# A change to a kernel

A Trainium2 kernel in raw Bass. Each change is traced through the code before it is run; then its result is given, and at the end why.

## The inputs

From the reference program:

~~~python
D_MODEL = 1024
BATCH = 1
SEQ = 256
DEPTH = 1
D_MIX = D_MODEL
CONV_WIDTH = D_MIX // 2
CONV_GROUPS = 8
CONV_K = 3
DN_WIDTH = D_MIX - CONV_WIDTH
DN_HEADS = 4
DN_HEAD_DIM = DN_WIDTH // DN_HEADS
DN_CONV_K = 4
DN_CHUNK = 64
IN_COLS = 3 * CONV_WIDTH + 4 * DN_WIDTH + 2 * DN_HEADS
MEM_LEN = 256
X_HEADS = 4
X_HEAD_DIM = D_MODEL // X_HEADS
PEER_HEADS = 8
PEER_KEYS = 128
PEER_EXPERTS = PEER_KEYS * PEER_KEYS
PEER_TOPK = 16
PEER_QDIM = 128
PEER_HALF = PEER_QDIM // 2
PEER_BLOCK = 128
EPS = 1e-6
DEPTH_2 = 2
GRID_W = 64
CTX_LEN = 256
N_MIXERS = 4
MIX_CONV = 0
MIX_POOL = 1
MIX_MLA = 2
MIX_CHUNK = 3
BRANCH = D_MODEL
CONV_WIDTH_2 = 31
POOL_WINDOWS = (2, 4, 8, 16)
POOL_GROUP = BRANCH // len(POOL_WINDOWS)
MLA_HEADS = D_MODEL // 128
MLA_NOPE = 128
MLA_ROPE = 64
MLA_V = 128
MLA_Q_RANK = 3 * D_MODEL // 8
MLA_KV_RANK = D_MODEL // 4
MLA_KVC = MLA_KV_RANK + MLA_ROPE
MLA_SCALE = (MLA_NOPE + MLA_ROPE) ** -0.5
ROPE_THETA = 10000.0
Q_BLOCK = 128
CHUNK = 128
def setup_inputs(seed=0):
    out = dict(first_inputs(seed))
    for name, value in second_inputs(seed + 1).items():
        if name != "x":
            out[name + "_2"] = value
    return out
def setup_inputs(seed=0):
    import zlib
    import numpy as np
    out = dict(_drawn_inputs(seed))
    spreads = {}
    factors = {'dn_norm': 5.277,
     'norm_x': 8.0,
     'norm_mem': 8.0,
     'norm_ffn': 15.006,
     'norm_final': 2.884,
     'norm_g_2': 3.661,
     'b_mod_2': 6.945,
     'cv_db_2': 8.0,
     'cv_ln_g_2': 7.356,
     'cv_ln_b_2': 33.805,
     'pl_scale_2': 6.447}
    for name, (base, spread) in spreads.items():
        noise = np.random.default_rng([zlib.crc32(name.encode()), seed]).standard_normal(out[name].shape)
        drawn = base * np.exp(spread * noise) if base else spread * noise
        out[name] = jnp.asarray(drawn.astype(out[name].dtype))
    for name, factor in factors.items():
        out[name] = (out[name] * factor).astype(out[name].dtype)
    return out
~~~

## The kernel

This version passes the check below. Parts that the changes do not touch are left out, as marked.

~~~python
from contextlib import ExitStack
import concourse.bass as bass
from concourse import mybir
F32 = mybir.dt.float32
U32 = mybir.dt.uint32
ALU = mybir.AluOpType
ACT = mybir.ActivationFunctionType
AX_X = mybir.AxisListType.X
P = 128
D = 1024
S = 256
KB = D // P
TT = S // P
# ... lines 14 to 18 left out
LOWEST = -3.0e38
COLS = {}
_n = 0
# ... lines 22 to 28 stand in the diff
CONST = {}
_n = 0
for _name, _w in (("ones", P), ("eps", 1), ("one", 1), ("iota16", 16), ("ident", P), ("upto", P), ("whole", P),
# ... lines 32 to 34 left out
NCONST = _n
NCONST_KEPT = CONST["count_inv"][0]
# ... lines 37 to 45 left out
LOADS = [(t, u) for t in range(TT) for u in CHAIN_UNITS[t]] + [(2, u) for u in LAST_UNITS]
# ... lines 47 to 52 left out
PAIRS = [(t, f"{u}{h}") for t in range(TT) for u in CHAIN_UNITS[t] for h in (("a", "b") if u.startswith("mem") else ("",))]
# ... lines 54 to 63 left out
for _i, _n in enumerate([f"{u}{g}" for u in ("c", "h", "z") for g in range(4)]
                        + [f"{u}{h}{g}" for u in ("mem_k0", "mem_k1", "mem_v0") for h in "ab" for g in range(4)]):
    FILLS[0].setdefault(FILL_FROM + _i // 2, []).append((_n[:-1], int(_n[-1])))
for _i, _n in enumerate([f"mem_v1{h}{g}" for h in "ab" for g in range(4)]):
    FILLS[0].setdefault(35 + _i // 2, []).append((_n[:-1], int(_n[-1])))
for _i, _n in enumerate([f"{u}{g}" for u in ("c", "h", "z") for g in range(4)]):
# ... lines 70 to 79 stand in the diff
               + ["intraT", "u", "wT"])
TILES = []
for _t in range(TT):
# ... lines 83 to 89 left out
G = 32
GROUPS = S // G
ROUNDS = 2 * GROUPS
# ... lines 93 to 97 left out
PER_TILE = SLOTS // TT
AUX = ["rep0.0", "rep0.1"]
for _q in range(GROUPS):
    AUX += ([f"back{_q - 1}"] if _q else []) + (["h3.0"] if _q == GROUPS // 2 else [])
    AUX += [f"rep{_q + 1}.{i}" for i in range(2)] if _q + 1 < GROUPS else []
AUX += [f"back{GROUPS - 1}", "h3.1"]
# ... lines 104 to 113 left out
for _s in range(64, 64 + 48):
    ROUTE_STEPS[_s] = [(10 + (_s - 64) // 8, 2 * ((_s - 64) % 8) + i) for i in range(2)]
CHAIN_STEPS = 53
# ... lines 117 to 123 stand in the diff
        sems = {}
        def sem(name):
            if name not in sems:
                sems[name] = ctx.enter_context(nc.semaphore(name))
            return sems[name]
        hA = sb("hA", [P, KB, S])
        xn = sb("xn", [P, KB, S])
        rinv = sb("rinv", [P, 1, S])
        wring = sb("wring", [P, W_SLOTS, KB, 512])
        cols = sb("cols", [P, NCOLS])
        const = sb("const", [P, NCONST_KEPT])
        small_w = sb("small_w", [P, KB, 8])
        modc = sb("modc", [P, 48])
        gmod = sb("gmod", [P, 2, KB])
# ... lines 138 to 144 stand in the diff
        hc_halo = sb("hc_halo", [P, 4, 2])
        dots = sb("dots", [P, 2, BATCH])
        gel = sb("gel", [P, 2, BATCH])
        arena = sb("arena", [P, 34308])
        ps = ctx.enter_context(nc.psum_tensor("ps", [P, 8, 512], F32))
        def col(name, i=0, n=1):
            return cols[:, COLS[name][0] + i:COLS[name][0] + i + n]
        def cst(name):
            return const[:, CONST[name][0]:CONST[name][0] + CONST[name][1]]
        ident, ones = cst("ident"), cst("ones")
        def area(first, n):
            return arena[:, first:first + n]
        def blocks(ap, b):
            return ap.rearrange("p (b t) -> p b t", b=b)
        def heads(first):
            return blocks(area(first, 512), NH)
        def flat(ap):
            return ap.rearrange("p a b -> p (a b)")
        def tokens(t):
            return slice(t * P, (t + 1) * P)
# ... lines 165 to 171 stand in the diff
        aq = blocks(area(R, 1024), KB)
# ... lines 173 to 178 stand in the diff
        qkv = blocks(area(M, 1536), 12)
        sq = blocks(area(M, 1024), KB)
        zT, oT = blocks(area(M, 512), 4), blocks(area(M + 1024, 512), 4)
        qkv_pad = area(M + 1536, 12 * 131).rearrange("p (b t) -> p b t", b=12)
        yT = blocks(area(M + 1536, 1024), KB)
        hc_pad = area(M + 2560, 4 * 130).rearrange("p (b t) -> p b t", b=4)
        M2 = M + 1536 + 12 * 131
        bT = blocks(area(M2, 512), 4)
        S_st = blocks(area(M2 + 512, 512), NH)
        norm2 = area(M2 + 1024, 1024)
        cT, o_norm = blocks(norm2[:, 0:512], 4), norm2[:, 512:1024]
        h3s = norm2[:, 0:512].rearrange("p (t i n) -> p t i n", t=2, i=2)
        M3 = M2 + 2048
        mem_kT = blocks(area(M3, 2048), KB)
        mem_v = area(M3 + 2048, 2048).rearrange("p (m n) -> p m n", m=2)
# ... lines 194 to 200 stand in the diff
        diag = area(M5 + 1888, 128).rearrange("p (s j b) -> p s j b", s=2, j=BATCH)
        hot = spare[:, 0:512].rearrange("p (s j a) -> p s j a", s=2, j=TOPK)
        cand, scr = spare[:, 0:256], spare[:, 256:512]
# ... lines 204 to 211 left out
        hB = blocks(area(12288, 2048), KB)
        ypad = area(0, 8 * 286).rearrange("p (b t) -> p b t", b=KB)
        sgb = blocks(area(2304, 512), 2)
        odd_taps = area(2816, S)
        products = [area(3072 + S * i, S) for i in range(PRODUCTS)]
        yc, gT, ycn = (blocks(area(5120 + 2048 * i, 2048), KB) for i in range(3))
        vpad = area(14336, 8 * 272).rearrange("p (b t) -> p b t", b=KB)
        win = [area(16512 + 544 * i, 544).rearrange("p (b t) -> p b t", b=2) for i in range(4)]
        pooled = blocks(area(18944, 2048), KB)
        count_inv = area(20992, 1024)
        sq_all = blocks(area(M3, 2048), KB)
        rms, root1, both = (area(M3 + 2048 + S * i, S).unsqueeze(1) for i in range(3))
        counts = {}
        def post(ins, name):
            counts[name] = counts.get(name, 0) + 1
            ins.then_inc(sem(name), 1)
            return counts[name]
        def signal(eng, name, n=1):
            counts[name] = counts.get(name, 0) + n
            eng.sem_inc(sem(name), n)
        def did(eng, ins, name):
            n = post(ins, name)
            eng.wait_ge(sem(name), n)
            return n
        def need(eng, name, n=1):
            eng.wait_ge(sem(name), n)
        def tile_bank(name):
            return 4 + TILE_NO[name] % TILE_BANKS
        def tile_ps(name):
            return ps[:, tile_bank(name), :]
        def tile_heads(name):
            return blocks(tile_ps(name), NH)
# ... lines 244 to 250 left out
        def pair_ps(t, name):
            return ps[:, PAIR_NO[t, name] % PAIR_BANKS, :]
# ... lines 253 to 258 left out
        def last_ps(p):
            return ps[:, p % LAST_BANKS, :]
# ... lines 261 to 265 left out
        aux_ps = ps[:, 2, :]
# ... lines 267 to 270 left out
            eng.wait_ge(sem("aux_free"), AUX_NO[name] + 1)
        def acc_ps(q):
            return ps[:, 7 if q % 2 else 3, 0:256]
# ... lines 274 to 283 stand in the diff
                if (t, u) == (2, "cv_ab2"):
                    sp.wait_ge(sem("chain_done"), TT)
                    sp.dma_start(count_inv, const_d[:, NCONST_KEPT:]).then_inc(sem("count_in"), 16)
                    sp.wait_ge(sem("row_free6"), GATHERS // RING)
                    sp.wait_ge(sem("row_free7"), GATHERS // RING)
                elif before and before[-1][0] == 2:
                    sp.wait_ge(sem("last_pairs"), FIRST_LAST[before[-1][1]] + LAST_PAIRS[before[-1][1]])
                elif before:
                    b, v = before[-1]
                    sp.wait_ge(sem("pairs"), PAIR_NO[b, v + "b" if v.startswith("mem") else v] + 1)
                if u == "grp":
                    sp.dma_start(wring[:, slot, 0:4, :].rearrange("p k n -> p (k n)"), grp_d).then_inc(sem(f"w_in{slot}"), 16)
                else:
# ... lines 297 to 323 stand in the diff
                    pool.wait_ge(sem("routed"), n // TOPK + 1)
                if n >= RING:
                    pool.wait_ge(sem(f"row_free{b}"), n // RING)
                pool.indirect_dma_start(ring[b], None, uv_d, bass.IndirectOffsetOnAxis(ap=idx[:, n:n + 1], axis=0)
                                        ).then_inc(sem(f"row_in{b}"), 16)
            for i, b in enumerate(CONV_POOL):
                for tap in range(1, CV_TAPS):
# ... lines 331 to 334 left out
                    post(pool.tensor_tensor(yc[:, b], products[(n - 1) % PRODUCTS] if tap == 1 else yc[:, b], products[n % PRODUCTS], ALU.add), "conv_sum")
# ... lines 336 to 338 left out
        def _(pe):
# ... lines 340 to 374 left out
            def quarter(t, name, g):
# ... lines 376 to 379 left out
                if name.startswith("mem_k"):
                    if name == "mem_k0a" and g == 0:
                        need(pe, "mem_n", KB)
                    for k in range(4 * (g % 2), 4 * (g % 2) + 4):
                        j = g // 2
                        mm = pe.matmul(out[:, j * S:(j + 1) * S], lhsT=w[:, k, (2 * half + j) * P:(2 * half + j + 1) * P],
                                       rhs=mem_n[:, k, :], start=(k == 0), stop=(k == KB - 1))
                elif memory:
                    for k in range(2 * g, 2 * g + 2):
                        mm = pe.matmul(out, lhsT=mem_n[:, k, half * P:(half + 1) * P], rhs=w[:, k, :],
                                       start=(k == 0), stop=(k == KB - 1))
                else:
                    for k in range(KB):
                        mm = pe.matmul(out[:, g * P:(g + 1) * P], lhsT=w[:, k, g * P:(g + 1) * P], rhs=xn[:, k, tokens(t)],
# ... lines 394 to 405 stand in the diff
                    o = out[:, h * P:(h + 1) * P]
                    if transpose:
                        mm = pe.transpose(o, lhs(h), ident)
# ... lines 409 to 412 left out
                if AUX_NO[name]:
                    pe.wait_ge(sem("aux_free"), AUX_NO[name])
            def repeated_tokens(q, i):
# ... lines 416 to 422 stand in the diff
                pe.wait_ge(sem("y_tok"), q + 1)
                aux_begin(f"back{q}")
                for i in range(2):
                    mm = pe.transpose(aux_ps[:, i * P:(i + 1) * P], ysb[q % 2][:, i * P:(i + 1) * P], ident)
                post(mm, "aux")
            def h3_sums(t):
                pe.wait_ge(sem("h3_squares"), t + 1)
                aux_begin(f"h3.{t}")
                for i in range(2):
                    for k in range(KB):
                        weight = gain2[:, k:k + 1].broadcast_to([P, P]) if i else ones
                        mm = pe.matmul(aux_ps[:, i * P:(i + 1) * P], lhsT=weight, rhs=sq[:, k, :], start=(k == 0), stop=(k == KB - 1))
                post(mm, "aux")
            def slot(s):
# ... lines 437 to 439 left out
                for j in range(BATCH):
# ... lines 441 to 443 left out
                    for c in range(4):
                        mm = pe.matmul(acc_ps(q)[G * c:G * (c + 1), :], lhsT=diag[:, s % 2, j, :], rhs=ring[b][:, D + 256 * c:D + 256 * (c + 1)],
                                       start=(p == 0 and j == 0), stop=(p == PER_GROUP - 1 and j == BATCH - 1))
                    mm.then_inc(sem(f"row_free{b}"), 1)
                if p == 2 and q:
                    tokens_back(q - 1)
# ... lines 450 to 457 stand in the diff
                def seg(i, h):
                    return qkv[:, 4 * i + h, :]
                def halves(name, first):
# ... lines 461 to 467 left out
                unit(t, "q", x, step, ready=lambda k: need(pe, "xn", 7 * t + 2) if k == 0 else None,
# ... lines 469 to 487 left out
                pe.matmul(out[:, 0:4], lhsT=cst("upto"), rhs=tiny[:, 8], start=True, stop=True)
                post(pe.matmul(out[:, 4:8], lhsT=cst("whole"), rhs=tiny[:, 8], start=True, stop=True), "tiles")
                four(f"gB.{t}", lambda h: tiny[:, 8, h:h + 1].broadcast_to([P, P]), lambda h: cst("upto"))
# ... lines 491 to 590 left out
                unit(t, "xq0", x, step, ready=halves("xn", 7 * t + 3), between=lambda: sum_channels(f"ss_h1.{t}", sq, P, half_squares))
# ... lines 592 to 629 left out
                unit(t, "pq0", x, step, ready=halves("xn", 7 * t + 5), between=lambda: sum_channels(f"ss_h2.{t}", sq, P, half_squares2))
                def key_scores(r):
                    need(pe, "pq", 2 * t + r + 1)
                    pe.wait_ge(sem("keys_in"), 16 * (t + 1))
                    for half in range(2):
                        rows = slice(64 * half, 64 * half + 64)
                        out = tile_begin(f"scores{r}{half}.{t}")
                        for q in range(4):
                            for h in range(4):
                                mm = pe.matmul(out[G * h:G * (h + 1), q * KEYS:(q + 1) * KEYS], lhsT=pq[rows, 4 * r + h, G * q:G * (q + 1)],
                                               rhs=keys[rows, 4 * r + h, :], start=True, stop=True)
# ... lines 641 to 646 stand in the diff
            at = [0]
# ... lines 648 to 665 stand in the diff
                for u, g in FILLS[1].get(at[0], ()):
                    quarter(1, u, g)
                at[0] += 1
            chain(1, beside)
            for s in range(CHAIN_STEPS, SLOTS):
                slot(s)
            tokens_back(GROUPS - 1)
# ... lines 673 to 693 left out
            for i in range(4):
                last_unit(f"cv_ab{i}", xn, ready=(lambda k: need(pe, "shifted", k + 1)) if i == 0 else None)
            last_unit("cv_g0", xn)
# ... lines 697 to 705 left out
            last_unit("cv_g1", xn, between=lambda: mean_of(range(KB - 1)))
# ... lines 707 to 711 left out
            last_unit("pl_v0", xn, ready=lambda k: need(pe, "shifted", KB + k + 1))
            for n in ("pl_v1", "pl_g0", "pl_g1"):
                last_unit(n, xn)
# ... lines 715 to 729 left out
        def _(act):
            def go(ins, name):
                return did(act, ins, name)
# ... lines 733 to 745 left out
            def gate_exp(r):
                act.wait_ge(sem("gate_arg"), r + 1)
                act.activation(gexp, gexp, ACT.Exp, accum_out=gsum).then_inc(sem("gate_exp"), 1)
            def repeated_tokens(q, i):
                aux_ready(act, f"rep{q}.{i}")
                if q >= 2:
                    need(act, "dots", (q - 1) * 2 * TOPK)
                aux_used_wait(act, act.copy(x_rep[q % 2][:, 512 * i:512 * (i + 1)], aux_ps), f"rep{q}.{i}")
                signal(act, "x_rep")
# ... lines 755 to 759 left out
            def h3_squares(t):
                need(act, "h2y", 4 * (t + 1))
                go(act.activation(sq, hA[:, :, tokens(t)], ACT.Square), "h3_squares")
            def h3_copy(t):
                aux_ready(act, f"h3.{t}")
                aux_used_wait(act, act.copy(h3s[:, t].rearrange("p i n -> p (i n)"), aux_ps[:, 0:256]), f"h3.{t}")
                signal(act, "h3_sums")
            def slot(s):
# ... lines 768 to 770 left out
                if p in (11, 13) and q + 1 < GROUPS:
                    repeated_tokens(q + 1, p // 2 - 5)
                if p == 5 and q == GROUPS // 2:
                    h3_squares(0)
                if p == 8 and q == GROUPS // 2:
# ... lines 776 to 784 left out
            def filled(t, u):
                pair_ready(act, t, u)
                if u == "c":
                    pair_used_wait(act, act.copy(cT, blocks(pair_ps(t, u), 4)), t, u)
                    signal(act, "cT")
                elif u == "z":
                    table(False)
                    pair_used_wait(act, act.activation(zT, blocks(pair_ps(t, u), 4), ACT.Silu), t, u)
                    signal(act, "zT")
                elif u.startswith("mem_k"):
                    b = 4 * int(u[5]) + 2 * "ab".index(u[6])
                    pair_used_wait(act, act.copy(mem_kT[:, b:b + 2, :], blocks(pair_ps(t, u), 2)), t, u)
# ... lines 797 to 801 left out
            def chain(t, step):
                h = hA[:, :, tokens(t)]
# ... lines 804 to 807 left out
                    tile_ready(act, f"{name}.{t}")
                    tile_used_wait(act, act.copy(dst, tile_heads(f"{name}.{t}")), f"{name}.{t}")
                    signal(act, done)
# ... lines 811 to 828 stand in the diff
                step()
                def qkv_in(i):
                    u = "qkv"[i]
# ... lines 832 to 834 left out
                    pair_used_wait(act, act.copy(qkv_pad[:, 4 * i:4 * i + 4, 3:3 + P], blocks(pair_ps(t, u), 4)), t, u)
                    signal(act, "qkv_in")
                def qkv_silu(i):
# ... lines 838 to 840 left out
                    go(act.activation(v, v, ACT.Silu), "qkv_act")
                step()
                qkv_in(0)
                if t == 0:
                    tile_ready(act, "ss_mem.0")
                    inverse_root(tile_ps("ss_mem.0")[:, 0:S], norm2[:, 0:S], 1.0 / D, "rinv_mem", "ss_mem.0")
# ... lines 847 to 854 left out
                for i in range(2):
                    if t == 0 and i == 0:
                        need(act, "mem_n", KB)
                    go(act.activation(blocks(norm2[:, 512 * i:512 * (i + 1)], 4), qkv[:, 4 * i:4 * i + 4, :], ACT.Square), "qk_squares")
# ... lines 859 to 865 left out
                go(act.activation(tiny[:, 2], tiny[:, 1], ACT.Exp, scale=-1.0), "act_step")
                go(act.activation(tiny[:, 5], tiny[:, 4], ACT.Exp, scale=-1.0), "act_step")
                if t == 0:
                    go(act.activation(tiny[:, 6], col("a_log", 0, NH), ACT.Exp), "act_step")
                go(act.activation(tiny[:, 5], tiny[:, 5], ACT.Ln, bias=cst("one")), "ln_z")
                pair_ready(act, t, "b")
                pair_used_wait(act, act.copy(bT, blocks(pair_ps(t, "b"), 4)), t, "b")
# ... lines 873 to 880 left out
                go(act.activation(E, E, ACT.Exp, scale=-1.0), "E")
# ... lines 882 to 911 left out
                act.dma_start(keys, keys_d).then_inc(sem("keys_in"), 16)
# ... lines 913 to 925 left out
                inverse_root(tile_ps(f"ss_h1.{t}")[:, 0:P], rinv[:, 0, tokens(t)], 1.0 / D, "rinv", f"ss_h1.{t}")
                step()
                step()
                for g in range(2):
                    step()
                    need(act, "att_max", 2 * t + g + 1)
                    for i in range(2):
                        h_no = 2 * g + i
                        ins = act.activation(prob[:, h_no], tile_ps(f"att_s{g}.{t}")[:, i * S:(i + 1) * S], ACT.Exp,
                                             bias=tiny[:, 14, h_no:h_no + 1], scale=float(S) ** -0.5, accum_out=tiny[:, 15, h_no:h_no + 1])
# ... lines 936 to 961 left out
                inverse_root(tile_ps(f"ss_h2.{t}")[:, 0:P], rinv[:, 0, tokens(t)], 1.0 / D, "rinv", f"ss_h2.{t}")
# ... lines 963 to 969 left out
                    signal(act, "scores")
                step()
                score_copy(0, 0)
# ... lines 973 to 978 stand in the diff
                step()
                score_copy(1, 0)
                step()
                score_copy(1, 1)
            act.dma_start(const[:, 0:CONST_FIRST], const_d[:, 0:CONST_FIRST]).then_inc(sem("const_in"), 16)
            at = [0]
            def fill():
                for u in FILLED[0].get(at[0], ()):
                    if u != "h":
# ... lines 988 to 995 stand in the diff
                for u in FILLED[1].get(at[0], ()):
                    if u != "h":
                        filled(1, u)
                at[0] += 1
            chain(1, beside)
            for s in range(CHAIN_STEPS, SLOTS):
                slot(s)
            tokens_out(GROUPS - 1)
# ... lines 1004 to 1006 left out
            inverse_root(h3s[:, :, 0], rms[:, 0].rearrange("p (t n) -> p t n", t=TT), 1.0 / D, "last_root")
            need(act, "h3_mean", 1)
            inverse_root(both[:, 0], both[:, 0], 1.0 / D, "last_root")
            def shifted(layer):
                for k in range(KB):
                    need(act, "unshifted", KB * layer + k + 1)
                    last = post(act.activation(xn[:, k], xn[:, k], ACT.Identity, bias=modc[:, 24 * layer + k:24 * layer + k + 1]), "shifted")
                need(act, "shifted", last)
            shifted(0)
            def tap_products(i, first, last):
                b = CONV_POOL[i]
                for tap in range(first, last):
# ... lines 1019 to 1022 left out
                    w = col("cv_dw", 8 * tap + b)
                    x = ypad[:, b, tap:tap + S]
                    if tap == 0:
                        post(act.activation(products[n % PRODUCTS], x, ACT.Identity, scale=w, bias=col("cv_db", b)), "product")
                    else:
                        post(act.activation(products[n % PRODUCTS], x, ACT.Copy, scale=w), "product")
# ... lines 1029 to 1033 left out
            def gate_silu(u, i):
                p = FIRST_LAST[u] + i
                last_ready(act, p)
                last_used_wait(act, act.activation(gT[:, 2 * i:2 * i + 2, :], blocks(last_ps(p), 2), ACT.Silu), p)
                signal(act, "gT")
            def sums_root(name, out, done):
                tile_ready(act, name)
                inverse_root(tile_ps(name)[:, 0:S], out, 1.0 / D, done, name)
            table(False)
            go(act.activation(warm[:], cst("one"), ACT.Sigmoid), "warm")
# ... lines 1044 to 1060 left out
            tile_used_wait(act, act.activation(rms[:, 0], tile_ps("mean")[:, 0:S], ACT.Copy, scale=1.0 / D), "mean")
# ... lines 1062 to 1080 left out
            for i in range(4):
                p = FIRST_LAST["pl_v0"] + i
                last_ready(act, p)
                last_used_wait(act, act.copy(vpad[:, 2 * i:2 * i + 2, 8:8 + S], blocks(last_ps(p), 2)), p)
# ... lines 1085 to 1089 left out
        def _(dve):
            V = nc.vector
            def go(ins, name="dve_step"):
                return did(dve, ins, name)
            B4 = [P, 2, TOPK, TOPK]
            def route(step, r):
# ... lines 1096 to 1119 left out
                elif step == 5:
                    so_far()
                    done(V.tensor_copy(topf, topi))
                    done(V.tensor_tensor(cand.rearrange("p (a b) -> p a b", a=TOPK), topv[:, 0].unsqueeze(2).broadcast_to(B4[:1] + B4[2:]),
                                         topv[:, 1].unsqueeze(1).broadcast_to(B4[:1] + B4[2:]), ALU.add))
# ... lines 1125 to 1134 left out
                elif step == 9:
                    so_far()
                    done(V.max_index(posn[:, 8:16], best[:, 8:16], scr))
                    post(V.tensor_tensor(gexp, best, best[:, 0:1].broadcast_to([P, TOPK]), ALU.subtract), "gate_arg")
# ... lines 1139 to 1145 left out
                elif step == 12:
                    so_far()
                    done(V.tensor_tensor(hot, pabf.unsqueeze(3).broadcast_to(B4),
                                         cst("iota16").unsqueeze(1).unsqueeze(1).broadcast_to(B4), ALU.is_equal))
                elif step == 13:
                    so_far()
                    done(V.tensor_tensor(hot, hot, topf.unsqueeze(2).broadcast_to(B4), ALU.mult))
                    dve.wait_ge(sem("gate_exp"), r + 1)
                    done(V.reciprocal(gsum, gsum))
                elif step == 14:
                    so_far()
                    done(V.tensor_reduce(picked, hot, AX_X, ALU.add))
                    done(V.tensor_tensor(gate[:, r * TOPK:(r + 1) * TOPK], gexp, gsum.broadcast_to([P, TOPK]), ALU.mult))
                elif step == 15:
                    so_far()
                    post(V.scalar_tensor_tensor(out=idx[:, r * TOPK:(r + 1) * TOPK], in0=picked[:, 0],
                                                scalar=float(KEYS), in1=picked[:, 1], op0=ALU.mult, op1=ALU.add), "routed")
            def group_done(q):
                aux_ready(dve, f"back{q}")
                h = hA[:, :, G * q:G * (q + 1)].rearrange("p (j i) t -> p i j t", i=2)
                y = aux_ps[:, 0:256].rearrange("p (i j t) -> p i j t", i=2, j=4)
                go(V.tensor_tensor(h[:, 0], y[:, 0], h[:, 0], ALU.add))
# ... lines 1168 to 1175 stand in the diff
                go(V.tensor_tensor(gain2[:], col("norm_final", 0, KB), col("norm_final", 0, KB), ALU.mult), "gain2")
                go(V.tensor_tensor(gain_both[:], col("norm_final", 0, KB), gmod[:, 0], ALU.mult))
            def slot(s):
                q, p = divmod(s, PER_GROUP)
                if p == 0:
                    need(dve, "x_rep", 2 * (q + 1))
                for j in range(BATCH):
                    n = BATCH * s + j
                    b = n % RING
                    dve.wait_ge(sem(f"row_in{b}"), 16 * (n // RING + 1))
                    post(V.tensor_tensor_reduce(out=ring[b][:, 0:D], in0=ring[b][:, 0:D], in1=x_rep[q % 2], scale=1.0, scalar=0.0,
# ... lines 1187 to 1193 stand in the diff
                dve.wait_ge(sem("gelu"), s + 1)
                if p % 8 == 0:
                    dve.wait_ge(sem("route"), counts["route"])
# ... lines 1197 to 1199 left out
                for j in range(BATCH):
                    n = BATCH * s + j
                    post(V.tensor_scalar(diag[:, s % 2, j], cst("stack"), gel[:, s % 2, j:j + 1], gate[:, n:n + 1],
                                         ALU.mult, ALU.mult), "diag")
            def chain(t, step):
                h, x = hA[:, :, tokens(t)], xn[:, :, tokens(t)]
                r = rinv[:, :, tokens(t)]
                def gained(gain, half=None):
                    k = slice(0, KB) if half is None else slice(4 * half, 4 * half + 4)
                    n = k.stop - k.start
                    go(V.tensor_tensor(x[:, k], h[:, k], col(gain, k.start, n).unsqueeze(2).broadcast_to([P, n, P]), ALU.mult), "xn")
                def rooted(u, dst, done):
                    pair_ready(dve, t, u)
                    pair_used_wait(dve, V.tensor_tensor(dst, blocks(pair_ps(t, u), 4), r.broadcast_to([P, 4, P]), ALU.mult), t, u)
                    signal(dve, done)
                def residual(u, half, gain):
                    k = slice(4 * half, 4 * half + 4)
                    pair_ready(dve, t, u)
                    pair_used_wait(dve, V.tensor_tensor(h[:, k], blocks(pair_ps(t, u), 4), h[:, k], ALU.add), t, u)
                    signal(dve, "resid")
                    gained(gain, half)
                if t == 0:
                    go(V.memset(qkv_pad[:, :, 0:3], 0.0), "pads")
                    dve.wait_ge(sem("cols_in"), 16)
                else:
                    go(V.tensor_copy(qkv_pad[:, :, 0:3], qkv_halo[:]), "pads")
                dve.wait_ge(sem(f"x_in{t}"), 16)
# ... lines 1227 to 1229 left out
                go(V.tensor_tensor(x, x, r.broadcast_to([P, KB, P]), ALU.mult), "xn")
                def qkv_conv(i):
                    need(dve, "qkv_in", 3 * t + i + 1)
                    for b in range(4 * i, 4 * i + 4, 4):
                        for tap in range(DN_TAPS):
                            for k in range(b, b + 4):
                                w = col("dn_conv_w", 12 * tap + k)
# ... lines 1237 to 1239 left out
                                else:
                                    need(dve, "dn_tap", last - 3)
                                    last = post(V.scalar_tensor_tensor(out=qkv[:, k], in0=src, scalar=w, in1=qkv[:, k],
                                                                       op0=ALU.mult, op1=ALU.add), "dn_tap")
# ... lines 1244 to 1249 left out
                if t == 0:
                    dve.wait_ge(sem("mem_in"), 16)
# ... lines 1252 to 1263 left out
                tile_used_wait(dve, V.tensor_tensor(tiny[:, 3], lg[:, 4:8], col("dt_bias", 0, NH), ALU.add), f"logits.{t}")
# ... lines 1265 to 1322 left out
                tile_used_wait(dve, V.tensor_tensor(T_T, tile_heads(f"NT.{t}"), mask("ident"), ALU.add), f"NT.{t}")
# ... lines 1324 to 1373 left out
                for c in (2 * t, 2 * t + 1):
# ... lines 1375 to 1387 left out
                    if c < 3:
                        tile_ready(dve, f"dS{c}")
                        if c:
                            tile_used_wait(dve, V.tensor_tensor(S_st, S_aged, tile_heads(f"dS{c}"), ALU.add), f"dS{c}")
# ... lines 1392 to 1399 left out
                go(V.tensor_tensor(zT, zT, blocks(o_norm, 4), ALU.mult))
                go(V.scalar_tensor_tensor(out=yT[:, 4:8], in0=oT, scalar=col("dn_norm"), in1=zT, op0=ALU.mult, op1=ALU.mult), "y_dn")
# ... lines 1402 to 1411 left out
                def att_scaled(g):
# ... lines 1413 to 1415 left out
                    go(V.tensor_tensor(p2, p2, tiny[:, 15, 2 * g:2 * g + 2].unsqueeze(2).broadcast_to([P, 2, S]), ALU.mult), "prob")
# ... lines 1417 to 1431 left out
                    step()
                    residual(f"xo{half}", half, "norm_ffn")
                step()
# ... lines 1435 to 1440 stand in the diff
                    for i in range(TOPK):
                        route(i, 0)
                step()
                step()
                rooted("pq1", pq[:, 4:8], "pq")
                go(V.tensor_tensor(x, x, r.broadcast_to([P, KB, P]), ALU.mult), "xn")
                step()
                step()
                need(dve, "scores", 4 * t + 4)
# ... lines 1450 to 1455 stand in the diff
            def gated_conv(t):
                if t:
                    V.tensor_copy(hc_pad[:, :, 0:2], hc_halo[:]).then_inc(sem("hc_edge"), 1)
# ... lines 1459 to 1463 left out
                pair_used_wait(dve, V.tensor_tensor(hc_pad[:, :, 2:2 + P], blocks(pair_ps(t, "h"), 4), cT, ALU.mult), t, "h")
            chain(0, fill)
            at[0] = 0
            def beside():
                slot(at[0])
                if "h" in FILLED[1].get(at[0], ()):
                    gated_conv(1)
                at[0] += 1
            chain(1, beside)
            for s in range(CHAIN_STEPS, SLOTS):
                slot(s)
            group_done(GROUPS - 1)
            def norm_mod(src, gain, by):
                for k in range(KB):
                    last = post(V.scalar_tensor_tensor(out=xn[:, k], in0=src[:, k], scalar=gain[:, k:k + 1], in1=by,
                                                       op0=ALU.mult, op1=ALU.mult), "unshifted")
                need(dve, "unshifted", last)
            def by_tile(ap):
                return ap.rearrange("p (t n) -> p t n", t=TT)
# ... lines 1483 to 1488 left out
            norm_mod(hA, gain_both, both[:, 0])
            for k in range(KB):
                last = post(V.scalar_tensor_tensor(out=hB[:, k], in0=hA[:, k], scalar=col("norm_final", k), in1=root1[:, 0],
# ... lines 1492 to 1498 left out
            def conv_taps(b, first=0, end=CV_TAPS):
                last = counts.get("tap", 0)
                for tap in range(first, end):
                    w = col("cv_dw", 8 * tap + b)
                    x = ypad[:, b, tap:tap + S]
                    acc = odd_taps if tap % 2 else yc[:, b]
                    if tap == 0:
                        last = post(V.tensor_scalar(acc, x, w, col("cv_db", b), ALU.mult, ALU.add), "tap")
                    elif tap == 1:
                        last = post(V.tensor_scalar(acc, x, w, None, ALU.mult), "tap")
                    else:
                        need(dve, "tap", last - 1)
                        last = post(V.scalar_tensor_tensor(out=acc, in0=x, scalar=w, in1=acc, op0=ALU.mult, op1=ALU.add), "tap")
# ... lines 1512 to 1545 left out
            def gated_residual(unit0, src, dst, layer, name):
                for i in range(4):
                    p = FIRST_LAST[unit0] + i
                    last_ready(dve, p)
                    for j in range(2):
                        k = 2 * i + j
                        ins = V.scalar_tensor_tensor(out=dst[:, k], in0=last_ps(p)[:, j * S:(j + 1) * S],
# ... lines 1553 to 1563 left out
            norm_mod(hA, gmod[:, 1], rms[:, 0])
            dve.wait_ge(sem("count_in"), 16)
            for g in range(4):
# ... lines 1567 to 1569 left out
                for i in range(g + 1):
                    step = 1 << i
                    n -= step
                    go(V.tensor_tensor(win[i][:, :, 0:n], src[:, :, 0:n], src[:, :, step:step + n], ALU.add))
                    src = win[i]
                first = 8 - w // 2
                inv = count_inv[:, g * S:(g + 1) * S].unsqueeze(1).broadcast_to([P, 2, S])
# ... lines 1577 to 1579 left out
            for g in range(4):
# ... lines 1581 to 1583 left out
                for j in range(2):
                    k = 2 * g + j
                    ins = V.scalar_tensor_tensor(out=ycn[:, k], in0=last_ps(p)[:, j * S:(j + 1) * S], scalar=col("pl_scale", k),
# ... lines 1587 to 1592 left out
            gated_residual("pl_out0", hA, hB, 1, "result")
def kernel(**inputs):
    import numpy as np
    import concourse.bacc as bacc
    from concourse.bass_utils import run_bass_kernel_spmd
    a = {n: np.asarray(v) for n, v in inputs.items()}
    f4 = np.float32
    def colmajor(v):
        return np.ascontiguousarray(v.reshape(-1, P).T)
    def to_blocks(x):
        return np.ascontiguousarray(x.T.reshape(-1, P, x.shape[0]).transpose(1, 0, 2))
    def unit(w, c=None):
        return w.reshape(KB, P, 512).transpose(1, 0, 2).reshape(P, KB * 512)
# ... lines 1606 to 1612 left out
        g[f"cv_g{i}"], g[f"cv_out{i}"], g[f"pl_out{i}"] = cv[:, 2048 + 512 * i:2560 + 512 * i], a["cv_w_out_2"][0][:, s], a["pl_w_out_2"][0][:, s]
        g[f"pl_v{i}"], g[f"pl_g{i}"] = pv[:, s], pv[:, 1024 + 512 * i:1536 + 512 * i]
    for i in range(4):
# ... lines 1616 to 1627 stand in the diff
    same = i // CHUNK == j // CHUNK
    const = np.zeros((P, NCONST), f4)
    def put(name, v):
        const[:, CONST[name][0]:CONST[name][0] + CONST[name][1]] = v
# ... lines 1632 to 1639 left out
    t = np.arange(S)
    put("count_inv", np.concatenate([1.0 / (np.clip(t + w - w // 2, 0, S) - np.clip(t - w // 2, 0, S)) for w in (2, 4, 8, 16)]))
    put("iota16", np.arange(16))
    put("stack", np.arange(P)[:, None] % G == np.arange(G)[None, :])
    put("eps", EPS)
# ... lines 1645 to 1651 stand in the diff
        "uv": np.concatenate([a["expert_u"][0], a["expert_v"][0]], axis=1),
    }
    nc = bacc.Bacc("TRN2", target_bir_lowering=False, num_devices=1)
    args = [nc.dram_tensor(f"{n}_dram", v.shape, mybir.dt.from_np(v.dtype), kind="ExternalInput").ap() for n, v in arrays.items()]
    out = nc.dram_tensor("out", (P, KB, S), F32, kind="ExternalOutput").ap()
    build(nc, *args, out)
    r = run_bass_kernel_spmd(nc, [{f"{n}_dram": v for n, v in arrays.items()}], core_ids=[0])
    o = r.results[0]["out"]
    return np.ascontiguousarray(o.transpose(2, 1, 0).reshape(1, S, D))
~~~

## The check

Each version is built for the chip and then run in the instruction-level simulator with its race detector on. The run must end, and the outputs must be finite and agree with the reference within bounds. A version can fail by a data race, a semaphore race, a deadlock, NaN or inf, wrong values, a read of memory that it has not written, or a refusal by the build. The simulator fills memory that was never written with NaN and refuses most reads of bytes that still belong to an earlier tile.

## Change 1, to the kernel above

~~~diff
--- before.py
+++ after.py
@@ -22,7 +22,7 @@
 for _name, _w in (("norm_mix", 8), ("norm_x", 8), ("norm_mem", 8), ("norm_ffn", 8), ("norm_final", 8),
                   ("norm_g0", 8), ("norm_g1", 8), ("conv_w", TAPS * 4), ("dn_conv_w", DN_TAPS * 12),
                   ("dn_norm", 1), ("cv_dw", CV_TAPS * 8), ("cv_db", 8), ("ln_g", 8), ("ln_b", 8),
-                  ("pl_scale", 8), ("b_mod", 48), ("c", 8), ("a_log", 4), ("dt_bias", 4)):
+                  ("pl_scale", 8), ("b_mod", 48), ("a_log", 4), ("dt_bias", 4)):
     COLS[_name] = (_n, _w)
     _n += _w
 NCOLS = _n
@@ -70,10 +70,9 @@
     FILLS[1].setdefault(FILL_FROM + _i, []).append((_n[:-1], int(_n[-1])))
 FILLED = [{s + 1: [u for u, g in f if g == 3] for s, f in FILLS[t].items()} for t in range(TT)]
 MOD_CHUNKS = 24
-MOD_SUMS = 4
-MOD_STEP = {}
-for _i in range(MOD_CHUNKS):
-    MOD_STEP.setdefault(8 + (15 * _i) // 8, []).append(_i)
+MOD_BUFFERS = 4
+MOD_STEP = {**{s: 1 for s in range(12, 26)}, **{s: 2 for s in range(27, 35)}, **{s: 1 for s in range(37, 41)},
+            **{s: 2 for s in range(41, 47)}, 49: 2}
 TILE_BANKS = 3
 CHAIN_TILES = (["logits", "ss_q", "ss_k", "gcum", "gB", "ktok", "vtok", "KK", "QK", "NT"]
                + ["P2", "PT2", "T2", "TT2", "P4", "PT4", "T4", "TT4", "P8", "T8", "TT8", "Y32", "T32", "TT32", "Y64", "TT64"]
@@ -117,7 +116,7 @@
 PRODUCTS = 8
 CONV_POOL = (1, 5)
 CONV_DVE = (0, 2, 3, 4, 6, 7)
-def build(nc, x_t, mem_t, cols_d, const_d, small_d, keys_d, units_d, grp_d, mod_d, uv_d, out_d, dbg=None):
+def build(nc, x_t, mem_t, cols_d, c_d, const_d, small_d, keys_d, units_d, grp_d, mod_d, uv_d, out_d, dbg=None):
     with ExitStack() as ctx:
         def sb(name, shape, dt=F32):
             return ctx.enter_context(nc.sbuf_tensor(name, shape, dt))
@@ -138,7 +137,6 @@
         gain2 = sb("gain2", [P, KB])
         gain_both = sb("gain_both", [P, KB])
         warm = sb("warm", [P, 1])
-        silu_c = sb("silu_c", [P, KB])
         gl = sb("gl", [P, 4, NH])
         tiny = sb("tiny", [P, 16, NH])
         qkv_halo = sb("qkv_halo", [P, 12, 3])
@@ -165,7 +163,7 @@
         ring = [area(2048 * b, 2048) for b in range(6)] + [wring[:, 2, 4 * i:4 * i + 4, :].rearrange("p k n -> p (k n)") for i in range(2)]
         mem_n = blocks(area(0, 2048), KB)
         mem_sq = blocks(area(2048, 2048), KB)
-        mod_w = area(4096, 4096).rearrange("p (s k n) -> p s k n", s=2, k=KB)
+        mod_w = area(4096, 8192).rearrange("p (s b d) -> p s b d", s=MOD_BUFFERS, b=2)
         R = 12288
         kbe, kdec, vbeta, qdec, E, N_, NT, T_, T_T, off32, off64, intra, Y = (heads(R + 512 * i) for i in range(13))
         intraT, u_tok, wT, v_new, S_aged, egB = E, N_, NT, T_, off32, Y
@@ -173,6 +171,7 @@
         prob = area(R + 1024, 1024).rearrange("p (h m) -> p h m", h=NH)
         probT = area(R + 2048, 1024).rearrange("p (h m t) -> p h m t", h=NH, m=2)
         ao = blocks(area(R + 3072, 1024), KB)
+        first_x = blocks(area(R + 1024, 256), KB)
         pq = blocks(area(R + 4096, 1024), KB)
         keys = blocks(area(R + 5120, 1024), PH)
         M = R + 13 * 512
@@ -194,7 +193,7 @@
         M4 = M3 + 4096
         all_scores = area(M4, 2048)
         x_rep = [area(M4 + 2048 + 1024 * i, 1024) for i in range(2)]
-        mod_p = x_rep[1].rearrange("p (s n) -> p s n", s=MOD_SUMS)
+        silu_c = x_rep[1]
         M5 = M4 + 4096
         spare = area(M5, 1376)
         ysb = [area(M5 + 1376 + 256 * i, 256) for i in range(2)]
@@ -274,10 +273,8 @@
         block = ctx.enter_context(nc.Block())
         @block.sync
         def _(sp):
-            for t in range(TT):
-                sp.dma_start(hA[:, :, tokens(t)], x_t[:, :, tokens(t)]).then_inc(sem(f"x_in{t}"), 16)
-                if t == 0:
-                    sp.dma_start(cols[:], cols_d).then_inc(sem("cols_in"), 16)
+            sp.dma_start(hA[:, :, tokens(0)], x_t[:, :, tokens(0)]).then_inc(sem("x_in0"), 16)
+            sp.dma_start(cols[:], cols_d).then_inc(sem("cols_in"), 16)
             for n, (t, u) in enumerate(LOADS):
                 slot = LOAD_SLOT[n]
                 before = [LOADS[i] for i in range(n) if LOAD_SLOT[i] == slot]
@@ -297,27 +294,21 @@
                     a = UNITS.index(u)
                     sp.dma_start(wring[:, slot].rearrange("p k n -> p (k n)"),
                                  units_d[a if a < UNITS.index("grp") else a - 1]).then_inc(sem(f"w_in{slot}"), 16)
+                if n == 0:
+                    sp.dma_start(mem_n, mem_t).then_inc(sem("mem_in"), 16)
+                if n == 2:
+                    sp.dma_start(hA[:, :, tokens(1)], x_t[:, :, tokens(1)]).then_inc(sem("x_in1"), 16)
             for i in range(4):
                 need(sp, "result", 2 * (i + 1))
                 sp.dma_start(out_d[:, 2 * i:2 * i + 2], hB[:, 2 * i:2 * i + 2]).then_inc(sem("stored"), 16)
             sp.wait_ge(sem("stored"), 4 * 16)
         @block.gpsimd
         def _(pool):
-            pool.wait_ge(sem("w_in0"), 16)
-            for i in range(2):
-                pool.dma_start(mod_w[:, i].rearrange("p k n -> p (k n)"), mod_d[i]).then_inc(sem(f"mod_in{i}"), 16)
-            need(pool, "silu_c")
+            pool.wait_ge(sem("w_in1"), 16)
             for i in range(MOD_CHUNKS):
-                w = mod_w[:, i % 2]
-                pool.wait_ge(sem(f"mod_in{i % 2}"), 16 * (i // 2 + 1))
-                did(pool, pool.tensor_tensor(w, w, silu_c[:].unsqueeze(2).broadcast_to([P, KB, 256]), ALU.mult), "pool_step")
-                did(pool, pool.tensor_tensor(w[:, 0:4], w[:, 0:4], w[:, 4:8], ALU.add), "pool_step")
-                did(pool, pool.tensor_tensor(w[:, 0:2], w[:, 0:2], w[:, 2:4], ALU.add), "pool_step")
-                if i >= MOD_SUMS:
-                    need(pool, "mod_sum", i - MOD_SUMS + 1)
-                did(pool, pool.tensor_tensor(mod_p[:, i % MOD_SUMS], w[:, 0], w[:, 1], ALU.add), "mod_part")
-                if i + 2 < MOD_CHUNKS:
-                    pool.dma_start(w.rearrange("p k n -> p (k n)"), mod_d[i + 2]).then_inc(sem(f"mod_in{i % 2}"), 16)
+                if i >= MOD_BUFFERS:
+                    pool.wait_ge(sem("mod_dot"), 2 * (i - MOD_BUFFERS + 1))
+                pool.dma_start(mod_w[:, i % MOD_BUFFERS].rearrange("p b d -> p (b d)"), mod_d[i]).then_inc(sem(f"mod_in{i % MOD_BUFFERS}"), 16)
             for n in range(GATHERS):
                 b = n % RING
                 if n % TOPK == 0:
@@ -394,12 +385,6 @@
                                        start=(k == 0), stop=(k == KB - 1))
                 if g == 3:
                     post(mm, "pairs")
-            def mod_chunk(i):
-                need(pe, "mod_part", i + 1)
-                for j in range(2):
-                    mm = pe.matmul(ps[:, 7, 2 * i + j:2 * i + j + 1], lhsT=mod_p[:, i % MOD_SUMS, j * P:(j + 1) * P], rhs=cst("one"),
-                                   start=True, stop=True)
-                post(mm, "mod_sum")
             def four(name, lhs, rhs, transpose=False):
                 out = tile_begin(name)
                 for h in range(NH):
@@ -416,7 +401,8 @@
                 aux_begin(f"rep{q}.{i}")
                 for j in range(4):
                     for c in range(4):
-                        mm = pe.matmul(aux_ps[G * c:G * (c + 1), j * P:(j + 1) * P], lhsT=xn[:, 4 * i + j, G * q:G * (q + 1)],
+                        mm = pe.matmul(aux_ps[G * c:G * (c + 1), j * P:(j + 1) * P],
+                                       lhsT=xn[:, 4 * i + j, G * q:G * (q + 1)] if q else first_x[:, 4 * i + j, :],
                                        rhs=ident, start=True, stop=True)
                 post(mm, "aux")
             def tokens_back(q):
@@ -450,8 +436,8 @@
                 if p == 7 and q == GROUPS // 2:
                     h3_sums(0)
                 if p in (10, 12) and q + 1 < GROUPS:
-                    if p == 10 and q + 1 == GROUPS // 2:
-                        need(pe, "xn", 14)
+                    if p == 10 and (q == 0 or q + 1 == GROUPS // 2):
+                        need(pe, "xn", 14 if q else 7)
                     repeated_tokens(q + 1, p // 2 - 5)
             def chain(t, step):
                 x = xn[:, :, tokens(t)]
@@ -641,6 +627,10 @@
                         post(mm, "tiles")
                         step()
                 key_scores(0)
+                if t == 0:
+                    need(pe, "first_x", 1)
+                    for i in range(2):
+                        repeated_tokens(0, i)
                 unit(t, "pq1", x, step)
                 key_scores(1)
             pe.wait_ge(sem("const_in"), 16)
@@ -648,18 +638,9 @@
             def fill():
                 for u, g in FILLS[0].get(at[0], ()):
                     quarter(0, u, g)
-                for i in MOD_STEP.get(at[0], ()):
-                    mod_chunk(i)
                 at[0] += 1
             chain(0, fill)
             assert at[0] == CHAIN_STEPS
-            for s, chunks in MOD_STEP.items():
-                if s >= CHAIN_STEPS:
-                    for i in chunks:
-                        mod_chunk(i)
-            need(pe, "xn", 7)
-            for i in range(2):
-                repeated_tokens(0, i)
             at[0] = 0
             def beside():
                 slot(at[0])
@@ -811,18 +792,18 @@
                 act.wait_ge(sem(f"x_in{t}"), 16)
                 go(act.activation(sq, h, ACT.Square), "squares")
                 if t == 0:
-                    act.dma_start(mem_n, mem_t).then_inc(sem("mem_in"), 16)
                     act.dma_start(small_w[:], small_d).then_inc(sem("small_in"), 16)
                     act.dma_start(const[:, CONST_FIRST:], const_d[:, CONST_FIRST:NCONST_KEPT]).then_inc(sem("const2_in"), 16)
+                    act.dma_start(silu_c, c_d).then_inc(sem("c_in"), 16)
                     act.wait_ge(sem("const_in"), 16)
                     table(True)
                 step()
                 tile_ready(act, f"ss_x.{t}")
                 inverse_root(tile_ps(f"ss_x.{t}")[:, 0:P], rinv[:, 0, tokens(t)], 1.0 / D, "rinv", f"ss_x.{t}")
                 if t == 0:
-                    act.wait_ge(sem("cols_in"), 16)
+                    act.wait_ge(sem("c_in"), 16)
                     table(False)
-                    go(act.activation(silu_c[:], col("c", 0, KB), ACT.Silu), "silu_c")
+                    go(act.activation(silu_c, silu_c, ACT.Silu), "silu_c")
                     act.wait_ge(sem("mem_in"), 16)
                     go(act.activation(mem_sq, mem_n, ACT.Square), "mem_squares")
                     table(True)
@@ -973,6 +954,8 @@
                 step()
                 score_copy(0, 1)
                 if t == 0:
+                    for i in range(2):
+                        repeated_tokens(0, i)
                     gate_exp(0)
                 step()
                 step()
@@ -988,8 +971,6 @@
                         filled(0, u)
                 at[0] += 1
             chain(0, fill)
-            for i in range(2):
-                repeated_tokens(0, i)
             at[0] = 0
             def beside():
                 slot(at[0])
@@ -1168,8 +1149,8 @@
                 aux_used_wait(dve, V.tensor_tensor(h[:, 1], y[:, 1], h[:, 1], ALU.add), f"back{q}")
                 signal(dve, "h2y")
             def modulation():
-                dve.wait_ge(sem("mod_sum"), MOD_CHUNKS)
-                go(V.tensor_tensor(modc[:], ps[:, 7, 0:48], col("b_mod", 0, 48), ALU.add), "mod_read")
+                dve.wait_ge(sem("mod_dot"), 2 * MOD_CHUNKS)
+                go(V.tensor_tensor(modc[:], modc[:], col("b_mod", 0, 48), ALU.add), "mod_read")
                 for layer in range(2):
                     go(V.scalar_tensor_tensor(out=gmod[:, layer], in0=modc[:, 24 * layer + 8:24 * layer + 16], scalar=1.0,
                                               in1=col(f"norm_g{layer}", 0, KB), op0=ALU.add, op1=ALU.mult))
@@ -1187,7 +1168,7 @@
                                                 op0=ALU.mult, op1=ALU.add, accum_out=dots[:, s % 2, j:j + 1]), "dots")
                 for r, i in ROUTE_STEPS[s]:
                     route(i, r)
-                if s == 4:
+                if s == 0:
                     modulation()
                 if p == 3 and q:
                     group_done(q - 1)
@@ -1435,6 +1416,8 @@
                 step()
                 need(dve, "rinv", 3 * t + 3)
                 rooted("pq0", pq[:, 0:4], "pq")
+                if t == 0:
+                    go(V.tensor_tensor(first_x, x[:, :, 0:G], r[:, :, 0:G].broadcast_to([P, KB, G]), ALU.mult), "first_x")
                 step()
                 step()
                 if t == 0:
@@ -1450,6 +1433,14 @@
                 signal(dve, "chain_done")
             at = [0]
             def fill():
+                for m in range(counts.get("mod_dot", 0), counts.get("mod_dot", 0) + MOD_STEP.get(at[0], 0)):
+                    i = m // 2
+                    if m == 0:
+                        need(dve, "silu_c", 1)
+                    dve.wait_ge(sem(f"mod_in{i % MOD_BUFFERS}"), 16 * (i // MOD_BUFFERS + 1))
+                    w = mod_w[:, i % MOD_BUFFERS, m % 2]
+                    post(V.tensor_tensor_reduce(out=w, in0=w, in1=silu_c, scale=1.0, scalar=0.0,
+                                                op0=ALU.mult, op1=ALU.add, accum_out=modc[:, m:m + 1]), "mod_dot")
                 if "h" in FILLED[0].get(at[0], ()):
                     gated_conv(0)
                 at[0] += 1
@@ -1616,12 +1607,12 @@
         g[f"cv_ab{i}"] = np.concatenate([cv[:, c:c + P] for k in (2 * i, 2 * i + 1) for c in (P * k, 1024 + P * k)], axis=1)
     units = np.stack([unit(g[u]) for u in UNITS if u != "grp"])
     grp = np.ascontiguousarray(a["pl_w_grp_2"][0].reshape(4, 2, P, 256).transpose(2, 0, 1, 3).reshape(P, 2048))
-    mod = np.ascontiguousarray(a["w_mod_2"].reshape(2, KB, P, 12, 256).transpose(0, 3, 2, 1, 4).reshape(MOD_CHUNKS, P, KB * 256))
+    mod = np.ascontiguousarray(a["w_mod_2"].reshape(2, D, 12, 2, P).transpose(0, 2, 4, 3, 1).reshape(MOD_CHUNKS, P, 2 * D))
     parts = {"norm_mix": a["norm_mix"], "norm_x": a["norm_x"], "norm_mem": a["norm_mem"], "norm_ffn": a["norm_ffn"],
              "norm_final": a["norm_final"], "norm_g0": a["norm_g_2"][0], "norm_g1": a["norm_g_2"][1],
              "conv_w": a["conv_w"], "dn_conv_w": a["dn_conv_w"], "dn_norm": a["dn_norm"], "cv_dw": a["cv_dw_2"],
              "cv_db": a["cv_db_2"], "ln_g": a["cv_ln_g_2"], "ln_b": a["cv_ln_b_2"], "pl_scale": a["pl_scale_2"],
-             "b_mod": a["b_mod_2"], "c": a["c_2"]}
+             "b_mod": a["b_mod_2"]}
     cols = np.concatenate([colmajor(parts[n]) if n in parts else
                            np.broadcast_to(a["dn_a_log" if n == "a_log" else "dn_dt_bias"][0], (P, NH)) for n in COLS], axis=1)
     i, j = np.indices((P, P))
@@ -1645,7 +1636,7 @@
     put("one", 1)
     arrays = {
         "x_t": to_blocks(a["x"][0]), "mem_t": to_blocks(a["mem"][0]),
-        "cols": np.ascontiguousarray(cols), "const": const,
+        "cols": np.ascontiguousarray(cols), "c": np.ascontiguousarray(np.broadcast_to(a["c_2"].reshape(1, D), (P, D))), "const": const,
         "small": np.ascontiguousarray(w_in[:, 3584:3592].reshape(KB, P, 8).transpose(1, 0, 2)),
         "keys": np.ascontiguousarray(a["peer_keys"][0].transpose(1, 3, 0, 2).reshape(P, PH, KEYS)),
         "units": units, "grp": grp, "mod": mod,
~~~

### Trace

1. The diff, hunk by hunk.
- COLS drops `c`; the host drops it from `parts`.
- MOD_SUMS goes. `MOD_BUFFERS = 4` and a new `MOD_STEP` give dots per DVE step.
- `build` takes `c_d`, and the host sends `c` as a [P, 1024] broadcast.
- The `silu_c` tensor goes; `silu_c = x_rep[1]`.
- `mod_w` grows from area(4096, 4096) to area(4096, 8192), four buffers of 2048.
- `first_x` sits at R+1024, 256 columns.
- Sync: `x_in1` moves after load 2, and `mem_in` moves from ACT to sync after load 0.
- Pool: no arithmetic, only chunk loads gated by `mod_dot`, after `w_in1`.
- PE: `mod_chunk` goes. `rep0.*` moves into chain 0 after `key_scores(0)`, reading `first_x`. `need xn 7` moves to slot 10 of q = 0.
- ACT: loads and activates the wide `silu_c`, and copies `rep0.*` earlier.
- DVE: `first_x`, the dots in `fill`, and `modulation` at s == 0 reading `modc`.
- Host: `mod` is laid out transposed.

2. Column layout. `reshape(2, D, 12, 2, P).transpose(0, 2, 4, 3, 1)` gives [layer, chunk, P, 2, D]. Dot m uses chunk m // 2 and half m % 2, so it fills column 24·layer + 2·chunk + half of `modc`. `modulation` reads `modc[:, 24 * layer + 8 : ...]`, which matches. The MOD_STEP total is 14 + 16 + 4 + 12 + 2 = 48, equal to 2·24. Values agree.

3. Is `silu_c` written before use and kept? ACT issues `act.dma_start(silu_c, c_d)`, waits `c_in` 16, applies Silu and posts `silu_c`; DVE waits for it at m == 0. The area `x_rep[1]` is next overwritten by ACT's `rep1.*` copies at slots 11 and 13. By then ACT has gone through `gelu` slots fed by DVE `dots`, which follow all mod dots on DVE. The old `mod_p` occupied the same bytes in chain 0. No fault found there.

4. `first_x`. It overlays the first quarter of `prob`. DVE writes it after `rooted("pq0", ...)`, whose pair PE computed after the attention transposes that consumed `prob`. The next writer of R+1024 is `vbeta` in chain 1, on DVE. That comes after `need(dve, "scores", 4 * t + 4)`, and score 4 follows PE's `key_scores(1)`, which follows the two `rep0` products in PE order. Matmuls complete in program order by the Trainium skill's TensorE page, so the reads are over. The value is x·r, where x at that point is h·gain: the later `V.tensor_tensor(x, x, r...)` has not yet run. Right value.

5. Could the moved `rep0` steps cycle? PE waits `first_x`, which needs only `pq0` and `rinv`. ACT copies `rep0` after `score_copy(0, 1)`, so `route` on DVE has its scores before. `gate_exp(0)` follows the copies, and route step 13 waits for it; PE does not wait on route at that place. No cycle. `aux_begin` for rep0.1 waits `aux_free` 1, which ACT posts after copying rep0.0.

6. Sync loads. `mem_in` and `x_in1` go out behind loads 0 and 2, whose slots have no earlier tenant. ACT waits `mem_in` 16 before `mem_squares`; `x_in1` is awaited in chain 1. Closed.

7. Chunk ring between Pool and DVE. For i = 4 Pool waits `mod_dot` 2, so dots 0 and 1 on buffer 0 are done. For i = 12 it waits 18, so chunk 8's dots 16 and 17 are done. For i = 23 it waits 40, so dots 38 and 39 (chunk 19, buffer 3) are done. DVE waits `mod_in3` 16·6 for chunk 23. Each buffer has one load in flight per semaphore, so the counts are not mixed. Between chunks the ring is ordered.

8. What follows the last chunk on Pool? The loop enters the gathers at once. `ring = [area(2048 * b, 2048) for b in range(6)] + ...` makes `ring[2]` to `ring[5]` cover 4096 to 12288, exactly the four mod buffers: buffer 0 is `ring[2]` and buffer 3, at 10240, is `ring[5]`. RING is 8 by that list. Gather 0 waits `routed` 1; gathers 1 to 7 wait for nothing further, as `if n % TOPK == 0` and `if n >= RING` both fail. Before the change Pool itself finished the products on `mod_w`, so its gathers came behind them through `did`; now DVE reads the buffers last.

9. So the question: does `routed` 1 imply `mod_dot` 48? The `routed` post is route step 15, run by DVE inside `for i in range(TOPK): route(i, 0)` under `if t == 0`. After that loop DVE's chain has `step(); step()`, `rooted("pq1", ...)`, the `xn` product, `step(); step()`, then `need scores` and `chain_done`: four steps. The chain has CHAIN_STEPS = 53 steps (PE asserts it; on DVE the slots `range(CHAIN_STEPS, SLOTS)` resume there after chain 1). Indices run 0 to 52, so the four after the route are 49, 50, 51 and 52.

10. MOD_STEP by dots: steps 12–25 do 0–13, 27–34 do 14–29, 37–40 do 30–33, 41–46 do 34–45, and step 49 does 46 and 47. Step 49 is the first step after `routed` is posted. Dots 46 and 47 have i = 23, buffer 3, columns 10240 to 12288. Each reads `w` and writes it in place (`out=w, in0=w`).

11. Gather 5 writes `ring[5]`, the same columns. Its only predecessors from DVE on Pool are `routed` 1 and `mod_dot` 40 (from chunk 23's issue). Neither covers dots 46 and 47, posted after `routed`. Nor does DVE wait for `row_in5` before them. Indirect DMA from Pool and the vector reduce therefore touch one memory with no semaphore between them. Chunk 22 (dots 44 and 45, step 46, `ring[4]`) is before the route, hence ordered; only buffer 3 is exposed.

12. In time, gather 5 would probably land after the two dots of roughly one microsecond each, since each gather has its own issue cost on Pool. That would keep values right in practice, yet it is not an ordering, and the race detector judges ordering.

13. Remaining place: `modulation` at s == 0 waits `mod_dot` 48, which DVE's own earlier posts satisfy, so no hang. `modc` columns are read after that wait. Some DVE chain lines are left out, so the index 49 rests on the 53-step total.

14. Weighing: values, waits and layouts hold, and the one open access is the gather into `ring[5]` against dots 46 and 47 at step 49, unordered on every schedule. The forecast is a data race in SBUF, reported before any wrong value.

Verdict before the run: it fails with a data race (chance of passing: 8 in 100).

### Result

The version failed with a data race.

~~~text
RaceCondition: Single-core race (core 0)
WRITE(arena) without proper synchronization with prior op WRITE(arena) that updates mod_in3 to 96, but this WRITE only waited on mod_in3 >= 80. Both are SDMA packets (numbered per (queue, engine) ring, over the whole run, in the order their producers registered them): prior is packets on SWDGE queue 0 (qPoolDynamic) engines 0,1,2,3,4,5,6,7,8,9,10,11,12,13,14,15 (#23 on engine 0); current is packets on SWDGE queue 0 (qPoolDynamic) engines 0,1,2,3,4,5,6,7,8,9,10,11,12,13,14,15 (#29 on engine 0): same ring (engine 0), but no packet from #23 up to (not including) #29 carries DMB or WB, and a bit o [cut]
Prior Instruction I-209 :  PL DMACopy wait:S[mod_dot]>=40 out=[dt.float32@arena_set+10240:[[34308, 128], [1, 2048]]] in=[dt.float32@mod_dram_set+6029312:[[2048, 128], [1, 2048]]] queue=qPoolDynamic mode=Copy oob_is_err=True cce_op=AluOpType.bypass single_packet=False ant_dge_precooked=False  update:S[mod_in3]+=16
Current Instruction I-228 :  PL DMACopy out=[dt.float32@arena_set+10240:[[34308, 128], [1, 2048]]] in=[dt.float32@uv_dram_set:[[2048, 16384], [1, 2048]], dt.uint32@arena_set+32809:[[34308, 128], [1, 1]], R[Pool_last_index_226]] queue=qPoolDynamic mode=Copy oob_is_err=True cce_op=AluOpType.bypass single_packet=False ant_dge_precooked=False  update:S[row_in5]+=16
~~~

## Trying a fix

Step 11 found it: I-209 is chunk 23 (`mod_in3` to 96), I-228 is gather 5 at `arena` 10240, and Pool's wait for `mod_dot` 40 proves only `mod_in3` 80. The message is cut. Pool needs `mod_dot` 48 before gathering; one wait covers all four buffers.

~~~diff
--- before.py
+++ after.py
@@ -310,4 +310,5 @@
                     pool.wait_ge(sem("mod_dot"), 2 * (i - MOD_BUFFERS + 1))
                 pool.dma_start(mod_w[:, i % MOD_BUFFERS].rearrange("p b d -> p (b d)"), mod_d[i]).then_inc(sem(f"mod_in{i % MOD_BUFFERS}"), 16)
+            pool.wait_ge(sem("mod_dot"), 2 * MOD_CHUNKS)
             for n in range(GATHERS):
                 b = n % RING
~~~

The 48th `mod_dot` comes after DVE has waited for `mod_in3` 96 and finished dots 46 and 47, so both the chunk's load and its in-place products precede gather 5. No cycle appears: the dots run in chain 0's `fill`, before any slot waits for a gathered row. The new wait adds no increment and no space. The remaining risk is a later fault that the early stop hid, for instance around `x_rep[1]`. Chance of passing: 88 in 100.

The patched version passed the check.

The run confirms that the wait for `mod_dot` 48 closes the reported race and causes no deadlock; the patched version was not run on a chip. The patch cures the fault with more order than needed. "Pool needs `mod_dot` 48 before gathering" holds only for gather 5: `routed` 1 already covers dots 0 to 45. Gathers 0 to 4 lose their freedom to start ahead of dots 46 and 47; a wait at `n == 5`, which was not run, would keep it. "Step 11 found it" holds for the missing order but not for the reported pair: step 11 names dots 46 and 47, not the load I-209.

## Why change 1 failed

The Trainium skill's page on DMA decides the case: DMAs through one engine or queue are not ordered in their writes, and a completion semaphore supplies that order. Before change 1, Pool itself waited for `mod_in` and ended each product with `did`, so its gathers followed. Values on a chip could come out wrong: gather 5 may overwrite weights before dots 46 and 47, or be overwritten by the load of chunk 23 or by the in-place output of those dots. How often was not measured.

The trace in hindsight. The decisive steps are 9 to 11: `routed` is posted before step 49, and only buffer 3 is exposed.

Step 14 is false in "the one open access is the gather into `ring[5]` against dots 46 and 47": the load of chunk 23 against gather 5 is open too, and that is the pair reported. Both come from the same missing order.

The recounts hold: waits 2, 18 and 40, columns 10240 to 12288, 48 dots, four steps after the route.

Step 6 ("no earlier tenant") and step 4 (`vbeta` written on DVE) rested on left-out lines. Step 12's timing was a guess, not run. The patched version, which keeps `49: 2`, shows that the layout, `first_x`, `silu_c` and the waits of steps 2 to 6 pass the check.

To carry over. When the last use of a buffer moves from the engine that starts the next DMA to another engine, check that some wait ahead of that DMA covers an increment that follows the other engine's wait for the buffer's earlier load and its last use of the bytes that the DMA overwrites.
